# A change to a kernel

A Trainium2 kernel in raw Bass for eight cores. Each change is traced through the code before it is run; then its result is given, and at the end why.

## The inputs

From the reference program:

~~~python
D_MODEL = 2048
BATCH = 16
SEQ = 2048
DEPTH = 4
N_CONV_LAYERS = DEPTH // 2
N_ATTN_LAYERS = DEPTH - N_CONV_LAYERS
CONV_WIDTH = 31
D_FF = 4 * D_MODEL
HEAD_DIM = 128
N_HEADS = D_MODEL // HEAD_DIM
N_KV_HEADS = 4
GROUP = N_HEADS // N_KV_HEADS
ROPE_DIM = HEAD_DIM // 4
ROPE_THETA = 500000.0
CMP_BLOCK = 32
CMP_STRIDE = 16
CMP_HIDDEN = 4 * HEAD_DIM
SEL_BLOCK = 64
SEL_TOP_N = 16
WINDOW = 512
WIN_QBLOCK = 128
SEL_QCHUNK = 16
N_BRANCH = 3
N_KV_TENSORS = 6
FORCE_BONUS = 1000.0
EPS = 1e-6
NEG = -1e30
kernel_name = "yoco_conformer_nsa_hybrid"
def setup_inputs(seed: int = 0) -> dict:
    key = jax.random.key(seed)
    ks = jax.random.split(key, 32)
    nA, nB = N_CONV_LAYERS, N_ATTN_LAYERS
    D = D_MODEL
    def nrm(k, shape, scale):
        return jax.random.normal(k, shape, jnp.float32) * scale
    def gain(k, shape):
        return 1.0 + 0.05 * jax.random.normal(k, shape, jnp.float32)
    kv_width = N_KV_TENSORS * N_KV_HEADS * HEAD_DIM
    in_width = N_HEADS * HEAD_DIM + N_BRANCH * N_HEADS
    flat = CMP_BLOCK * HEAD_DIM
    return {
        "x": nrm(ks[0], (BATCH, SEQ, D), 1.0),
        "ln_mix_pre": gain(ks[1], (DEPTH, D)),
        "ln_mix_post": gain(ks[2], (DEPTH, D)),
        "ln_mlp_pre": gain(ks[3], (DEPTH, D)),
        "ln_mlp_post": gain(ks[4], (DEPTH, D)),
        "conv_w_pw1": nrm(ks[5], (nA, D, 2 * D), D ** -0.5),
        "conv_b_pw1": nrm(ks[6], (nA, 2 * D), 0.01),
        "conv_w_dw": nrm(ks[7], (nA, CONV_WIDTH, D), CONV_WIDTH ** -0.5),
        "conv_b_dw": nrm(ks[8], (nA, D), 0.01),
        "conv_ln_g": gain(ks[9], (nA, D)),
        "conv_ln_b": nrm(ks[10], (nA, D), 0.01),
        "conv_w_pw2": nrm(ks[11], (nA, D, D), D ** -0.5),
        "conv_b_pw2": nrm(ks[12], (nA, D), 0.01),
        "ln_kv": gain(ks[13], (D,)),
        "w_kv": nrm(ks[14], (D, kv_width), D ** -0.5),
        "cmp_pe_k": nrm(ks[15], (CMP_BLOCK, HEAD_DIM), 0.02),
        "cmp_pe_v": nrm(ks[16], (CMP_BLOCK, HEAD_DIM), 0.02),
        "cmp_k_w1": nrm(ks[17], (flat, CMP_HIDDEN), flat ** -0.5),
        "cmp_k_w2": nrm(ks[18], (CMP_HIDDEN, HEAD_DIM), CMP_HIDDEN ** -0.5),
        "cmp_v_w1": nrm(ks[19], (flat, CMP_HIDDEN), flat ** -0.5),
        "cmp_v_w2": nrm(ks[20], (CMP_HIDDEN, HEAD_DIM), CMP_HIDDEN ** -0.5),
        "attn_w_in": nrm(ks[21], (nB, D, in_width), D ** -0.5),
        "attn_w_o": nrm(ks[22], (nB, N_HEADS * HEAD_DIM, D), (N_HEADS * HEAD_DIM) ** -0.5),
        "mlp_w_up": nrm(ks[23], (DEPTH, D, D_FF), D ** -0.5),
        "mlp_w_down": nrm(ks[24], (DEPTH, D_FF, D), D_FF ** -0.5),
    }
~~~

## The kernel

This version passes the check below. Parts that the changes do not touch are left out, as marked.

~~~python
from contextlib import ExitStack
from collections import defaultdict
import numpy as np
import concourse.bass as bass
import concourse.mybir as mybir
from concourse.bass_utils import run_bass_kernel_spmd
F32 = mybir.dt.float32
BF16 = mybir.dt.bfloat16
AF = mybir.ActivationFunctionType
ALU = mybir.AluOpType
D = 2048
KC = 16
S = 2048
T = 512
NT = S // T
NSEQ = 2
NTILE = NSEQ * NT
# ... lines 18 to 22 left out
NG = 4
NCMP = 127
SCALE = 128 ** -0.5
NEGB = -30000.0
SLABN = 256
NPE = 18
NQ = 4
NSLOT = 3
# ... lines 31 to 34 left out
BEATS = 2 * 8 * NQ
LEAD = 2.5
LEADH = 0.8
# ... lines 38 to 44 left out
IDB, TRI, TRW, EXN = 0, 128, 256, 384
# ... lines 46 to 48 left out
class Memory:
    def __init__(self, nc, es):
        self.nc = nc
        n = NTILE * T
        self.xT = nc.dram_tensor("xT", [D, n], F32, kind="ExternalInput")
# ... lines 54 to 65 left out
        self.kc_scr = [nc.dram_tensor(f"kc_scr{b}", [8, 128, S], BF16) for b in range(NSEQ)]
# ... lines 67 to 69 left out
        self.h2 = [nc.dram_tensor(f"h2_{g}", [D, T], F32) for g in range(NTILE)]
        self.ws = {}
        for name, kdim, ncols in (
# ... lines 73 to 77 left out
            self.ws[name] = nc.dram_tensor(f"ws_{name}", [nslab, 128, KC * SLABN], BF16)
        self.off = 16512
        def sb(name, shape, dt, at=None):
# ... lines 81 to 89 left out
        self.slot = [sb(f"slot{i}", [128, KC, SLABN], BF16) for i in range(NSLOT)]
        self.xnF = [sb(f"xnF{k}", [128, T], BF16) for k in range(KC)]
# ... lines 92 to 95 left out
        B = self.off
        self.y = [sb(f"y{k}", [128, T], F32) for k in range(KC)]
        self.hb = [sb(f"hb{i}", [128, T], F32) for i in range(NHB)]
# ... lines 99 to 115 left out
        self.sqN = {"attn": [sb(f"sqN{i}", [128, T], BF16, R + 24576 + 1024 * i) for i in range(NSQN)],
                    "kv": [sb(f"sqK{i}", [128, T], BF16, R + 8192 + 1024 * i) for i in range(NSQN)]}
# ... lines 118 to 135 left out
        self.biash = sb("biash", [128, 8], F32)
# ... lines 137 to 143 left out
        self.kv = [kvset(0, A), kvset(1, B + 16384)]
        b2 = B + 16384 + 12416
# ... lines 146 to 153 left out
        self.kst = [sb(f"kst{i}", [128, T], BF16, C + 1024 * i) for i in range(4)]
        self.vst = [sb(f"vst{i}", [128, 4, 256], BF16, C + 4096 + 2048 * i) for i in range(2)]
        self.kcb = [sb(f"kcb{b}", [128, 4, S], BF16, B + 16384 * b) for b in range(2)]
        self.hidc = [sb(f"hidc{b}", [128, 4, 508], BF16, C + 8192 + 4096 * b) for b in range(2)]
        self.peT32 = sb("peT32", [128, 64], F32, AC)
        self.peT16 = sb("peT16", [128, 64], BF16, AC + 256)
# ... lines 160 to 162 left out
        self.bank = {b: nc.alloc_psum_tensor(f"ps_{b}", [128, 512], F32) for b in names}
        self.sem = {}
        self.es = es
    def s(self, name):
        if name not in self.sem:
            self.sem[name] = self.es.enter_context(self.nc.semaphore(name))
        return self.sem[name]
    def vec(self, name, l, k):
        c = VEC[name] + l * KC + k
        return self.vecs[:, c:c + 1]
def chunk(t, g, k):
    if t.shape[1] == T:
        return t[k * 128:(k + 1) * 128, :]
    return t[k * 128:(k + 1) * 128, g * T:(g + 1) * T]
WEIGHT = {"P1G": 32, "P1A": 32, "P2": 32, "WO": 32, "Q": 34, "KP": 32, "KR": 34, "KVV": 32, "TP": 18, "TD": 10, "TA": 2,
          "TSS": 2, "ROT": 1, "G": 10, "CS": 2, "CP": 3, "AT": 2, "AS": 2, "AP": 1, "LN1": 1, "SEL": 2, "CB": 16, "CH": 32,
          "CO": 4}
class Plan:
    def __init__(self):
        self.n = defaultdict(int)
        self.items = []
# ... lines 184 to 186 left out
        self.fring = 0
        self.mring = 0
        self.sring = 0
# ... lines 190 to 195 stand in the diff
    def add(self, op, pos=None, **kw):
        kw["op"] = op
        kw["pos"] = pos
        self.items.append(kw)
        return kw
    def spread(self, first, lo, hi):
        items = self.items[first:]
        total = sum(WEIGHT.get(t["op"], 0.05) for t in items)
        at = 0.0
# ... lines 205 to 208 left out
    def slab(self, name, idx, w=SLABN):
        return dict(n=None, name=name, idx=idx, w=w, free=None, end=None)
    def take(self, b, until):
        free = self.bank_end.get(b)
# ... lines 213 to 226 left out
    def mbank(self, until):
        b = ("m0", "m1", "m2")[self.mring % 3]
        self.mring += 1
        return b, self.take(b, until)
    def sbank(self, until):
# ... lines 232 to 238 stand in the diff
        dx = (at[1] - at[0]) / KC
        loads = [self.hnbuf(("sqN", self.tick("sqN"))) for k in range(KC)]
# ... lines 241 to 250 stand in the diff
            x = self.tick("xn")
            i, free = self.hnbuf(("xn", x))
            self.add("NC", at[2] + (at[3] - at[2]) * k / KC, p=p, k=k, src=src, hb=i, free=free, gain=gain)
    def postnorm(self, src, gain, gain2, base):
# ... lines 255 to 257 left out
        a, dx = base + 51.4, 0.32
# ... lines 259 to 272 left out
    def out_proj(self, op, name, bias, base):
        st = self.take("sM", ("pn0", self.n["pn0"] + 1))
        for i in range(8):
            sl = self.slab(name, i)
            bk = []
# ... lines 278 to 282 left out
            at = base + 42.5 + i
            self.add(op, at, j=self.job, i=i, slab=sl, banks=bk, bias=bias)
            for m in range(2):
                self.add("P2S", at + 0.95 if i < 7 else at + 0.5, c=2 * i + m, q=bk[m]["q"], st=st if i == 0 and m == 0 else None)
    def conv(self, l, g, it):
# ... lines 288 to 294 stand in the diff
            for gate in (1, 0):
                if not gate and i:
                    self.conv_tail(l, j, i - 1)
                if i < 8:
                    sl = self.slab(f"pw1_{l}", 8 * gate + i)
                    bk = []
                    for m in range(2):
                        sem = "sig" if gate else "glu"
                        o = self.tick(sem)
                        b, free = self.mbank((sem, o))
# ... lines 305 to 346 left out
        b, free = self.mbank(("ya", o))
# ... lines 348 to 350 left out
    def mlp(self, l, g, it):
        t = self.fjob
        base = BEATS * it
        nch = 0
        for q in range(NQ):
            for up in (1, 0):
                for i in range(8):
                    sl = self.slab(f"up{l}" if up else f"down{l}", q * 8 + i)
                    for m in range(2):
                        o = self.tick("r" if up else "d")
                        b, free = self.fbank(("r" if up else "d", o))
                        x = dict(b=b, free=free, fb=self.tick("fb"), o=o, c=2 * i + m)
                        if up:
                            x["h"] = self.tick("hid")
                        for part in range(4):
                            self.add("U" if up else "DN", base + nch / 2 + part / 8, t=t, q=q, i=i, m=m, slab=sl, part=part, x=x)
                        if not up and q == NQ - 1:
                            self.add("DS", base + nch / 2 + 1.4, t=t, c=x["c"])
                        nch += 1
                    sl["end"] = ("fb", self.n["fb"])
        base += BEATS
        self.add("FN0", base + 1.0, t=t)
        for k in range(KC):
# ... lines 374 to 381 stand in the diff
            for half in range(2):
                sl = self.slab("wkv", 2 * tensor + half)
                bk = []
                for m in range(2):
                    o = self.tick("kst")
                    b, free = self.mbank(("kst", o))
                    bk.append(dict(b=b, free=free, mb=self.tick("mb"), o=o, ks=self.tick("kring") - 1, gi=tensor * 4 + half * 2 + m))
                sl["end"] = ("mb", self.n["mb"])
                self.add("KP", g=g, slab=sl, banks=bk, first=tensor == 0 and half == 0, p=self.norm - 1)
        for tensor in (2, 4):
            for half in range(2):
                sl = self.slab("wkv", 2 * tensor + half)
                bk = []
                for m in range(2):
                    o = self.tick("xs")
                    b, free = self.mbank(("xs", o))
# ... lines 398 to 404 stand in the diff
            for half in range(2):
                sl = self.slab("wkv", 2 * tensor + half)
                bk = []
                for tb in range(4):
                    o = self.tick("vst")
                    b, free = self.mbank(("vst", o))
                    bk.append(dict(b=b, free=free, mb=self.tick("mb"), o=o))
                sl["end"] = ("mb", self.n["mb"])
                self.add("KVV", g=g, slab=sl, banks=bk, ring=self.tick("vring") - 1, gi=which * 4 + half * 2)
# ... lines 414 to 443 stand in the diff
        b, qt = divmod(g, NT)
# ... lines 445 to 454 stand in the diff
            for m in range(2):
                xs = self.tick("xs")
                o = self.tick("q16")
# ... lines 458 to 464 stand in the diff
        free = self.take("sM", ("gt", self.tick("gt")))
        self.add("G", slab=sl, free=free, x=self.tick("x"), j=j)
        sl["end"] = ("x", self.n["x"])
        gx = self.n["x"]
        qr0 = self.n["qr"] - NH
        q0 = self.n["q16"] - NH
        pv2 = {}
        self.kv_load(j, b, qt, 0, gx, pv2)
        for gi in range(NG):
            if gi + 1 < NG:
                self.kv_load(j, b, qt, gi + 1, gx, pv2)
            self.group(j, b, qt, gi, q0, qr0)
            pv2[gi] = self.n["pv"]
# ... lines 478 to 487 stand in the diff
        return f1, f2
# ... lines 489 to 495 stand in the diff
            e, ec = self.tick("e"), self.tick("ec")
            bn, free = self.sbank(("ec", ec))
# ... lines 498 to 513 left out
        items = []
# ... lines 515 to 523 left out
        LAG = 2
        q = []
        late = []
        for idx in range(len(items) + LAG):
# ... lines 528 to 539 left out
            if idx >= LAG:
                it = items[idx - LAG]
# ... lines 542 to 557 left out
    def finish(self):
        self.items.sort(key=lambda t: t["pos"])
# ... lines 560 to 567 left out
        self.pv_at = {}
        self.x_at = {}
# ... lines 570 to 576 stand in the diff
            op = t["op"]
            if op in ("CP", "AP"):
# ... lines 579 to 588 left out
            if op in ("P2", "KVV"):
                end = ("mb", t["banks"][-1]["mb"])
            if op == "KVE":
                end = ("pv", t["pv"])
# ... lines 593 to 605 left out
    def pool_order(self, casts):
        out = []
        fb = []
        first = {}
        for i, t in enumerate(self.items):
            op = t["op"]
            if op in ("NA", "NC", "PN1", "FN1"):
                out.append((t["pos"] - LEADH, i, t))
            elif op in ("KL", "AUX", "AT0", "CM0", "CL"):
                out.append((t["pos"], i, t))
            elif op == "ROT" and t["store"] is not None:
                out.append((t["pos"] + 0.3, i, t))
            if op in ("U", "DN") and t["part"] == 3:
                fb.append(t["pos"])
            if "slab" in t:
                for sl in (t["slab"] if type(t["slab"]) is list else [t["slab"]]):
                    first.setdefault((sl["name"], sl["idx"]), t["pos"])
        n = [sum(c[7] <= l for c in casts) for l in range(4)]
        for k, c in enumerate(casts):
            if c[7] == 0:
                at = first[c[5], c[6]] - 40
            else:
                lo, width = ((1.2, 5), (6.6, 8), (16, 8))[c[7] - 1]
                at = BEATS * (lo + width * (k - n[c[7] - 1]) / (n[c[7]] - n[c[7] - 1]))
# ... lines 630 to 635 stand in the diff
    for l in range(2):
# ... lines 637 to 658 stand in the diff
    out = []
    def one(name, src, lead, kg, ng, nng, ncols):
# ... lines 661 to 693 left out
        self.M = M
        self.n = defaultdict(int)
        self.seen = defaultdict(int)
    def wait_ge(self, sem, n):
        if n > self.seen[sem]:
            self.e.wait_ge(self.M.s(sem), n)
            self.seen[sem] = n
    def then_inc(self, ins, sem):
        ins.then_inc(self.M.s(sem), 1)
        self.n[sem] += 1
        return self.n[sem]
    def wait_free(self, free):
        if free is not None:
            self.wait_ge(free[0], free[1])
def sync_program(e, M, plan, cast_at):
    L = Lane(e, M)
    E = M.ext
    def load(dst, src, sem):
        e.dma_start(out=dst, in_=src).then_inc(M.s(sem), 16)
# ... lines 713 to 718 left out
        src = M.ws[name][idx].rearrange("p (kc n) -> p kc n", n=SLABN)[:, :, 0:w]
# ... lines 720 to 740 left out
def pool_program(e, M, plan, casts):
    L = Lane(e, M)
    E = M.ext
    def load(dst, src, sem):
        e.dma_start(out=dst, in_=src).then_inc(M.s(sem), 16)
    def load_h(t):
        L.wait_free(t["free"])
        kind, g, job = t["src"]
# ... lines 749 to 765 left out
    for t in plan.pool_order(casts):
# ... lines 767 to 778 left out
        elif op in ("NA", "NC", "PN1"):
            load_h(t)
        elif op == "FN1":
# ... lines 782 to 784 left out
            L.wait_ge(f"d_yst{t['k']}", 16 * (t["t"] + 1))
            load(M.hf[u % NHF][:, :], chunk(M.h1[t["g"]], t["g"], t["k"]), f"d_hf{u % NHF}")
        elif op == "AT0":
            L.wait_ge("xnF", 16 * 16)
# ... lines 789 to 794 left out
        elif op == "AUX":
            qt = t["qt"]
            L.wait_ge("ns", t["ns"])
            load(M.tkb[:, :].rearrange("p (qb j) -> p qb j", j=32),
                 E["topk_bias"][qt * T:(qt + 1) * T, :].rearrange("(qb p) j -> p qb j", p=128), "d_tkb")
# ... lines 800 to 805 stand in the diff
            g, gi = t["store"]["g"], t["store"]["gi"]
            ti = g % NT
            i = t["dst"][1] % 4
            load(M.kT_scr[g // NT][gi][:, ti * T:(ti + 1) * T], M.kst[i][:, :], f"d_kss{i}")
        elif op == "CM0":
# ... lines 811 to 828 stand in the diff
            nk = (qt + 1) * T
            k0 = max(0, qt * T - T)
            d = M.kv[gi % 2]
# ... lines 832 to 846 stand in the diff
            load(d["kw"][:, 0:nk - k0], kscr[4 + gi][:, k0:nk], f"d_kw{i}")
            load(d["vs"][:, 0:nk // 128, 0:128], vscr[gi][0:nk, :].rearrange("(kt p) d -> p kt d", p=128), f"d_vs{i}")
# ... lines 849 to 854 left out
def tensor_program(e, M, plan):
    L = Lane(e, M)
    bank = M.bank
    def slab_in(sl):
        n = sl["n"]
        L.wait_ge(f"d_slot{n % NSLOT}", 16 * (n // NSLOT + 1))
        return M.slot[n % NSLOT]
    def proj(t, xin, ready, sem, which):
        sl = slab_in(t["slab"])
        for m, x in enumerate(t["banks"]):
            L.wait_free(x["free"])
            for kc in range(KC):
                if ready is not None:
                    L.wait_ge(*ready(kc))
                mm = e.matmul(bank[x["b"]][:, :], sl[:, kc, m * 128:(m + 1) * 128], xin[kc][:, :],
                              start=kc == 0, stop=kc == KC - 1)
            L.then_inc(mm, sem)
    def stat(b, buf, first, last):
        return e.matmul(bank[b][:, :], M.ones[:, :], buf[:, :], start=first, stop=last)
    def stat_m(q, k, st):
        L.wait_free(st)
        L.wait_ge("sqM", q)
        L.then_inc(stat("sM", M.sqM[(q - 1) % 2], k == 0, k == KC - 1), "sqMr")
# ... lines 878 to 887 left out
    OP = ("m2", "sL")
    fresh = set()
    L.wait_ge("pconst", 1)
    for t in plan.items:
        op = t["op"]
        if op == "NAS":
            L.wait_free(t["st"])
            L.wait_ge("sqN", t["q"])
            L.then_inc(stat(t["bk"], M.sqN[t["kind"]][(t["q"] - 1) % NSQN], t["k"] == 0, t["k"] == KC - 1), "sqNr")
# ... lines 897 to 901 left out
        elif op == "TP":
# ... lines 903 to 909 left out
            L.then_inc(mm, "mb")
        elif op == "TSS":
# ... lines 912 to 917 left out
            L.then_inc(stat("sL", M.ybf[(t["yb"] - 1) % 2], c == 0, c == KC - 1), "ybfr")
# ... lines 919 to 921 left out
        elif op in ("P2S", "PN1S"):
            stat_m(t["q"], t["c"] if op == "P2S" else t["k"], t["st"])
        elif op in ("U", "DN"):
# ... lines 925 to 928 left out
            for kc in range(4 * t["part"], 4 * t["part"] + 4):
                if op == "U":
                    if t["q"] == 0 and x["c"] == 0:
                        L.wait_ge("xnF", KC * t["t"] + kc + 1)
# ... lines 933 to 937 left out
                mm = e.matmul(bank[x["b"]][:, :], sl[:, kc, m * 128:(m + 1) * 128], xin[:, :], start=kc == 0, stop=kc == KC - 1)
            if t["part"] == 3:
                L.then_inc(mm, "fb")
# ... lines 941 to 951 left out
        elif op == "KVV":
            sl = slab_in(t["slab"])
            for tb, x in enumerate(t["banks"]):
                L.wait_free(x["free"])
                for kc in range(KC):
                    mm = e.matmul(bank[x["b"]][:, 0:256], M.xnM[kc][:, tb * 128:(tb + 1) * 128], sl[:, kc, :],
                                  start=kc == 0, stop=kc == KC - 1)
                L.then_inc(mm, "mb")
        elif op == "CB":
            s0, s1 = slab_in(t["slab"][0]), slab_in(t["slab"][1])
            L.wait_ge("cw", 1)
            L.wait_free(t["free"])
            for jj in range(2):
                for r in range(32):
                    mm = e.matmul(bank[t["bank"]][:, jj:jj + 1], (s0, s1)[r // 16][:, r % 16, jj * 128:(jj + 1) * 128],
                                  M.peT16[:, t["kv"] * 32 + r:t["kv"] * 32 + r + 1], start=r == 0, stop=r == 31)
            L.then_inc(mm, "mb")
        elif op == "CH":
            s0, s1 = [M.slot[x["n"] % NSLOT] for x in t["slab"]]
            b, jj = t["b"], t["jj"]
# ... lines 972 to 985 stand in the diff
                    mm = e.matmul(bank[t["bank"]][:, 0:508], M.w2b[:, hc, :], M.hidc[b][:, hc, :], start=hc == 0, stop=hc == 3)
            else:
                for gi in range(NG):
                    for hc in range(4):
                        mm = e.matmul(bank[t["bank"]][0:NCMP, gi * 128:(gi + 1) * 128],
                                      M.hidc[b][:, hc, gi * NCMP:(gi + 1) * NCMP], M.w2b[:, hc, :],
                                      start=hc == 0, stop=hc == 3)
            L.then_inc(mm, "mb")
# ... lines 994 to 996 left out
        elif op == "G":
            sl = slab_in(t["slab"])
            L.wait_free(t["free"])
            for qb in range(4):
                for kc in range(KC):
                    mm = e.matmul(bank["sM"][:, qb * 48:(qb + 1) * 48], M.xnM[kc][:, qb * 128:(qb + 1) * 128], sl[:, kc, 0:48],
                                  start=kc == 0, stop=kc == KC - 1)
# ... lines 1004 to 1010 stand in the diff
            L.wait_free(t["free"])
            out = bank[t["bank"]][0:NCMP, :]
            e.matmul(out, M.kcmpT[:, gb, 0:NCMP], M.q16[h][:, :], start=True, stop=False)
            L.then_inc(e.matmul(out, M.cbf[0:NCMP, IDB:IDB + NCMP], M.cmpmask[0:NCMP, :], start=False, stop=True), "s")
        elif op == "CP":
# ... lines 1016 to 1020 left out
            mm = pv(OP, M.E[(t["e"] - 1) % 3], NCMP, M.vcmp[0:NCMP, gb, :], range(4), set(OP))
            L.then_inc(mm, "pv")
            L.wait_free(t["xfree"])
            L.wait_ge("ec", t["ec"])
            for qb in range(4):
                c = r * 128 + qb * 32
                mm = e.matmul(bank["sM"][:, c:c + 32], M.Ec[(t["ec"] - 1) % 2][0:NCMP, qb * 128:(qb + 1) * 128],
                              M.cf32[0:NCMP, OVL:OVL + 32], start=True, stop=True, skip_group_check=True)
            L.then_inc(mm, "x")
        elif op == "ST":
            L.wait_ge("ns", t["ns"])
            L.wait_free(t["free"])
            for qb in range(4):
                mm = e.transpose(bank["sM"][0:32, qb * 128:(qb + 1) * 128], M.notsel[:, qb * 32:(qb + 1) * 32], identf)
            L.then_inc(mm, "x")
        elif op == "AS":
            it = t["it"]
# ... lines 1038 to 1041 left out
            L.wait_ge("qr", t["qr"])
# ... lines 1043 to 1045 left out
            if br == 1:
                L.wait_ge(f"d_ks{t['gi'] % 2}", 16 * nld)
                L.wait_ge("nt", t["nt"])
# ... lines 1049 to 1061 left out
        elif op == "AP":
# ... lines 1063 to 1072 left out
            L.wait_ge("vone", 2 * t["kl"])
# ... lines 1074 to 1080 left out
            L.then_inc(mm, "pv")
        elif op == "AT":
            L.wait_ge("ep", t["ep"])
            L.wait_free(t["free"])
            for qb in range(4):
                mm = e.matmul(bank["sM"][:, qb * 128:(qb + 1) * 128], M.accb[t["r"]][:, qb, 0:128], identb, start=True, stop=True,
                              skip_group_check=True)
            L.then_inc(mm, "x")
# ... lines 1089 to 1091 left out
def scalar_program(e, M, plan):
    L = Lane(e, M)
    bank = M.bank
    def act(out, in_, func, sem=None, bias=None, scale=None):
        kw = {}
        if bias is not None:
            kw["bias"] = bias
        if scale is not None:
            kw["scale"] = scale
        ins = e.activation(out=out, in_=in_, func=func, **kw)
        return L.then_inc(ins, sem) if sem else None
# ... lines 1103 to 1105 left out
    def rstd(dst, src, sem, scale):
        L.wait_ge(sem, act(dst[:, :], src[:, :], AF.Ln, sem, bias=M.epsb[:, 1:2], scale=scale))
# ... lines 1108 to 1110 left out
    for t in plan.items:
        op = t["op"]
        if op == "NA":
            i, q = t["hb"], t["q"]
            L.wait_ge(f"d_hn{i % NHN}", 16 * (i // NHN + 1))
# ... lines 1116 to 1123 stand in the diff
            act(M.sqN[t["kind"]][(q - 1) % NSQN][:, :], M.hn[i % NHN][:, :], AF.Square, "sqN")
        elif op == "NB":
            L.wait_ge("sqNr", t["q"])
# ... lines 1127 to 1154 left out
        elif op in ("P2", "WO"):
# ... lines 1156 to 1170 left out
        elif op == "YS":
# ... lines 1172 to 1174 left out
            e.dma_start(out=chunk(M.h1[g], g, k), in_=M.y[k][:, :]).then_inc(M.s(f"d_yst{k}"), 16)
        elif op == "PN2":
            L.wait_ge("sqMr", t["q"])
            L.wait_ge("xnF", KC * t["j"])
# ... lines 1179 to 1200 left out
            e.dma_start(out=chunk(dst, t["g"], t["k"]), in_=M.hf[u % NHF][:, :]).then_inc(M.s(f"d_hst{u % NHF}"), 16)
        elif op == "KP":
            for x in t["banks"]:
# ... lines 1204 to 1219 stand in the diff
                L.wait_ge("qr", x["xs"] - 2)
                act(M.xs[(x["xs"] - 1) % 2][0:32, :], bank[x["b"]][0:32, :], AF.Copy, "xs")
        elif op == "KVV":
            i = t["ring"]
            if i >= 2:
                for m in range(2):
                    L.wait_ge(f"d_vst{i % 2}{m}", 16 * (i // 2))
            for tb, x in enumerate(t["banks"]):
                L.wait_ge("mb", x["mb"])
                n = act(M.vst[i % 2][:, tb, :], bank[x["b"]][:, 0:256], AF.Copy, "vst")
            L.wait_ge("vst", n)
            ti = t["g"] % NT
            for m in range(2):
                dst = M.v_scr[t["g"] // NT][t["gi"] + m][ti * T:(ti + 1) * T, :].rearrange("(tb p) d -> p tb d", p=128)
                e.dma_start(out=dst, in_=M.vst[i % 2][:, :, m * 128:(m + 1) * 128]).then_inc(M.s(f"d_vst{i % 2}{m}"), 16)
        elif op == "CB":
            L.wait_ge("mb", t["mb"])
            c = t["kv"] * 4 + t["ng"] * 2
            act(M.biash[:, c:c + 2], bank[t["bank"]][:, 0:2], AF.Copy, "cb")
# ... lines 1239 to 1245 stand in the diff
            b = t["b"]
            L.wait_ge("mb", t["mb"])
            L.wait_ge("vc0", 2)
            if t["kv"] == 0:
                act(M.kcmpT[:, b * 4:(b + 1) * 4, 0:NCMP], bank[t["bank"]][:, 0:508].rearrange("p (g n) -> p g n", g=4), AF.Copy, "co")
            else:
                act(M.vcmp[0:NCMP, b * 4:(b + 1) * 4, 0:128], bank[t["bank"]][0:NCMP, :].rearrange("p (g n) -> p g n", g=4), AF.Copy, "co")
        elif op == "Q":
            if t["i"] == 0:
# ... lines 1255 to 1270 stand in the diff
        elif op == "G":
            L.wait_ge("x", t["x"])
            act(M.gt[:, :], bank["sM"][:, 0:192], AF.Sigmoid, "gt")
        elif op == "CS":
            L.wait_ge("s", t["s"])
            L.wait_ge("qr", t["qr"])
            L.wait_ge("pv", plan.pv_at.get(t["e"] - 3, 0))
            src = bank[t["bank"]][0:NCMP, :]
            act(M.E[(t["e"] - 1) % 3][0:NCMP, :], src, AF.Exp, "e", scale=SCALE)
            L.wait_ge("x", plan.x_at.get(t["ec"] - 2, 0))
# ... lines 1281 to 1284 left out
        elif op == "AS":
            c0, c1 = t["it"]["c0"], t["it"]["c1"]
            L.wait_ge("s", t["s"])
            L.wait_ge("pv", plan.pv_at.get(t["e"] - 3, 0))
# ... lines 1289 to 1292 left out
def vector_program(e, M, plan):
    L = Lane(e, M)
    bank = M.bank
# ... lines 1296 to 1299 left out
    def ts(out, in0, s1, op0, s2=None, op1=None):
# ... lines 1301 to 1303 left out
    def epilogue(t, h, br, r, eps, first, last=False):
        sl = t["slot"]
        rd = M.rdb[:, sl * 4:sl * 4 + 4]
        c4 = M.c4b[:, sl * 4:sl * 4 + 4]
        L.wait_ge("pv", t["pv"])
        L.wait_ge("gt", t["j"] - 15)
        pair = (bank["m2"], bank["sL"])
        if eps:
            for i, bk in enumerate(pair):
                n = L.then_inc(ts(rd[:, 2 * i:2 * i + 2], bk[:, 128:258:129], 1e-30, ALU.add), "rd")
            L.wait_ge("rd", n)
            n = L.then_inc(e.reciprocal(out=rd, in_=rd), "rd")
        else:
            for i, bk in enumerate(pair):
                n = L.then_inc(e.reciprocal(out=rd[:, 2 * i:2 * i + 2], in_=bk[:, 128:258:129]), "rd")
# ... lines 1319 to 1337 left out
    for t in plan.items:
# ... lines 1339 to 1400 left out
        elif op == "PN1":
# ... lines 1402 to 1405 left out
            L.wait_ge("h1", L.then_inc(stt(y[:, :], y[:, :], M.vec(t["gain"][0], t["gain"][1], k), M.rstd2[:, :],
                                           ALU.mult, ALU.mult), "h1"))
            L.then_inc(tt(y[:, :], y[:, :], M.hb[i % NHB][:, :], ALU.add), "h1")
        elif op == "NF":
# ... lines 1410 to 1412 left out
            L.then_inc(stt(M.xnF[k][:, :], M.y[k][:, :], M.vec(t["gain"][0], t["gain"][1], k), M.rstdX[:, :],
# ... lines 1414 to 1434 left out
        elif op == "ROT":
            xs = M.xs[(t["xs"] - 1) % 2]
            kind, d = t["dst"]
# ... lines 1438 to 1441 left out
            L.wait_ge("qr", t["qr"] - 1)
# ... lines 1443 to 1447 left out
            L.then_inc(tt(dst[0:32, :], t1, t2, ALU.add), "qr")
        elif op == "CM0":
# ... lines 1450 to 1461 stand in the diff
            L.wait_ge("x", t["x"])
            if r == 0:
                L.wait_ge("ns", L.n["ns"])
                L.wait_ge("xnF", L.n["xnF"])
# ... lines 1466 to 1474 left out
        elif op == "SEL":
# ... lines 1476 to 1485 left out
            L.then_inc(ins, "ns")
# ... lines 1487 to 1491 left out
    M = Memory(nc, es)
    plan = build_plan()
# ... lines 1494 to 1535 left out
    kl = np.arange(128)[:, None]
# ... lines 1537 to 1545 left out
    jj = np.arange(32)[None, :]
    cf[0:NCMP, OVL:OVL + 32] = ((16 * n < 64 * jj + 64) & (16 * n + 32 > 64 * jj)).astype(np.float32)
    pos = np.arange(S, dtype=np.float32)
# ... lines 1549 to 1580 left out
~~~

## The check

Each version is built for the chip and then run in the instruction-level simulator with its race detector on. The run must end, and the outputs must be finite and agree with the reference within bounds. A version can fail by a data race, a semaphore race, a deadlock, NaN or inf, wrong values, a read of memory that it has not written, or a refusal by the build. The simulator fills memory that was never written with NaN and refuses most reads of bytes that still belong to an earlier tile. The race detector takes semaphore waits and drains, with what follows from them, as order. Queue order serves between TensorE's matmuls and transposes, except in the row-tile case below; on another engine it does not order a compute instruction's write after an earlier compute instruction's read, whatever the distance. It also counts as data races, when nothing orders them, two engines on one PSUM bank and 32-partition quadrant, reads included; two matmuls from different row tiles of one tiling mode into one bank and quadrant; and two Pool instructions in which different Q7 cores both read or both write the same 16 partitions, the cores being counted from each operand's start partition. A wait on an engine's compute instruction covers its earlier compute instructions. Most reads of SBUF or PSUM bytes last written under another tensor's name are refused, padding included.

## Change 1, to the kernel above

~~~diff
--- before.py
+++ after.py
@@ -190,6 +190,8 @@
         self.job = 0
         self.norm = 0
         self.fjob = 0
+        self.wo_mb = 0
+        self.sq_attn = 0
     def tick(self, sem, k=1):
         self.n[sem] += k
         return self.n[sem]
@@ -232,7 +234,8 @@
         b = ("m0", "m1")[self.sring % 2]
         self.sring += 1
         return b, self.take(b, until)
-    def prenorm(self, src, gain, kind, bk, at):
+    def prenorm(self, src, gain, kind, at):
+        bk = "sL"
         p = self.norm
         self.norm += 1
         st = self.take(bk, ("nb", self.n["nb"] + 1))
@@ -241,10 +244,13 @@
         for k in range(KC):
             q = self.n["sqN"] - KC + k + 1
             i, free = loads[k]
-            self.add("NA", at[0] + dx * k, p=p, k=k, src=src, hb=i, free=free, q=q, kind=kind, x=self.n["x"], qr=self.n["qr"])
+            self.add("NA", at[0] + dx * k, p=p, k=k, src=src, hb=i, free=free, q=q, kind=kind, x=self.n["x"], qr=self.n["qr"],
+                     mb=self.wo_mb)
         for k in range(KC):
             q = self.n["sqN"] - KC + k + 1
             self.add("NAS", at[0] + dx * (k + 1.8), k=k, q=q, bk=bk, kind=kind, st=st if k == 0 else None)
+        if kind == "attn":
+            self.sq_attn = self.n["sqN"]
         self.tick("nb", 2)
         self.add("NB", at[0] + dx * (KC + 1.9), p=p, q=self.n["sqN"], bk=bk)
         for k in range(KC):
@@ -288,7 +294,7 @@
         src = ("x", g, 0) if l == 0 else ("h2", g, g)
         j = self.job
         base = BEATS * it
-        self.prenorm(src, ("ln_mix_pre", l), "attn", "sL", [base - BEATS + x for x in (46, 54, 58.3, 63.5)])
+        self.prenorm(src, ("ln_mix_pre", l), "attn", [base - BEATS + x for x in NORM])
         a = len(self.items)
         first = g % NT == 0
         for i in range(9):
@@ -374,8 +380,8 @@
             self.add("FN1", base + 1.2 + 0.35 * k, t=t, g=g, l=l, k=k)
             self.add("HS", base + 1.2 + 0.35 * (k + 1), t=t, g=g, l=l, k=k)
         self.fjob += 1
-    def keys(self, g, lo, width):
-        self.prenorm(("h2", g, NTILE + g), ("ln_kv", 0), "kv", "sM", (lo - 6.2, lo - 2.2, lo - 1.4, lo - 0.1))
+    def keys(self, g, lo, width, norm):
+        self.prenorm(("h2", g, NTILE + g), ("ln_kv", 0), "kv", norm)
         a = len(self.items)
         self.add("RT", ti=g % NT, qr=self.n["qr"], x=self.n["x"], co=self.n["co"])
         for tensor in (0, 1):
@@ -398,7 +404,7 @@
                     bk.append(dict(b=b, free=free, mb=self.tick("mb"), xs=o, ks=self.tick("kring") - 1,
                                    gi=(0 if tensor == 2 else 4) + half * 2 + m))
                 sl["end"] = ("mb", self.n["mb"])
-                self.add("KR", g=g, slab=sl, banks=bk)
+                self.add("KR", g=g, slab=sl, banks=bk, sq=self.sq_attn)
                 for x in bk:
                     self.rot(x["xs"], ("kst", x["ks"]), dict(g=g, gi=x["gi"]))
         for which, tensor in ((0, 3), (1, 5)):
@@ -414,30 +420,31 @@
         self.spread(a, lo, lo + width)
     def rot(self, xs, dst, store=None):
         self.add("ROT", xs=xs, dst=dst, qr=self.tick("qr"), store=store)
-    def compress(self, lo, hi):
+    def compress(self, b2, lo, hi):
         a = len(self.items)
-        self.add("CM0", qr=self.n["qr"])
-        self.tick("cw")
+        if b2 == 0:
+            self.add("CM0", qr=self.n["qr"])
+            self.tick("cw")
         for kv in range(2):
-            self.add("CL", kv=kv, mb=self.n["mb"], cw=self.n["cw"])
+            self.add("CL", kv=kv, b=b2, mb=self.n["mb"], cw=self.n["cw"], qr=self.n["qr"], j=self.job, n=2 * b2 + kv + 1)
             self.tick("cw")
             w1 = "cmp_k_w1" if kv == 0 else "cmp_v_w1"
             for ng in range(2):
                 sl = [self.slab(w1, kg * 2 + ng) for kg in range(2)]
-                o = self.tick("cb")
-                b, free = self.mbank(("cb", o))
-                self.add("CB", kv=kv, ng=ng, slab=sl, bank=b, free=free, mb=self.tick("mb"))
-                for b2 in range(NSEQ):
-                    for jj in range(2):
-                        o = self.tick("ch")
-                        b, free = self.mbank(("ch", o))
-                        self.add("CH", kv=kv, ng=ng, b=b2, jj=jj, slab=sl, bank=b, free=free, mb=self.tick("mb"), cb=self.n["cb"])
+                if b2 == 0:
+                    o = self.tick("cb")
+                    b, free = self.mbank(("cb", o))
+                    self.add("CB", kv=kv, ng=ng, slab=sl, bank=b, free=free, mb=self.tick("mb"))
+                for jj in range(2):
+                    o = self.tick("ch")
+                    b, free = self.mbank(("ch", o))
+                    self.add("CH", kv=kv, ng=ng, b=b2, jj=jj, slab=sl, bank=b, free=free, mb=self.tick("mb"), cb=self.n["cb"],
+                             sq=self.n["sqN"])
                 for x in sl:
                     x["end"] = ("mb", self.n["mb"])
-            for b2 in range(NSEQ):
-                o = self.tick("co")
-                b, free = self.mbank(("co", o))
-                self.add("CO", kv=kv, b=b2, bank=b, free=free, mb=self.tick("mb"), ch=self.n["ch"])
+            o = self.tick("co")
+            b, free = self.mbank(("co", o))
+            self.add("CO", kv=kv, b=b2, bank=b, free=free, mb=self.tick("mb"), ch=self.n["ch"], cw=self.n["cw"])
         self.spread(a, lo, hi)
     def attn(self, l, g, it, lo, norm):
         la = l - 2
@@ -445,10 +452,10 @@
         j = self.job
         base = BEATS * it
         src = ("h2", g, NTILE * (l - 1) + g)
-        self.prenorm(src, ("ln_mix_pre", l), "attn", "sL", norm)
+        self.prenorm(src, ("ln_mix_pre", l), "attn", norm)
         a = len(self.items)
         self.add("RT", ti=qt, qr=self.n["qr"], x=self.n["x"], co=self.n["co"])
-        self.add("AUX", j=j, qt=qt, ns=self.n["ns"])
+        self.add("AUX", j=j, qt=qt, ns=self.n["ns"], co=self.n["co"])
         for i in range(8):
             sl = self.slab(f"win{la}", i)
             bk = []
@@ -458,7 +465,8 @@
                 bn, free = self.mbank(("q16", o))
                 bk.append(dict(b=bn, free=free, mb=self.tick("mb"), xs=xs, o=o, h=2 * i + m))
             sl["end"] = ("mb", self.n["mb"])
-            self.add("Q", j=j, i=i, slab=sl, banks=bk, p=self.norm - 1, x=self.n["x"])
+            self.add("Q", j=j, i=i, slab=sl, banks=bk, p=self.norm - 1, x=self.n["x"], co=self.n["co"],
+                     nt=self.n["kring"] // 16)
             for x in bk:
                 self.rot(x["xs"], ("q", x["h"]))
         sl = self.slab(f"win{la}", 8, 48)
@@ -478,10 +486,11 @@
         self.add("KVE", pv=self.n["pv"], ep=self.n["ep"])
         self.spread(a, base + lo, base + 41)
         self.out_proj("WO", f"wo{la}", None, base)
+        self.wo_mb = self.n["mb"]
         self.postnorm(src, ("ln_mix_post", l), ("ln_mlp_pre", l), base)
     def kv_load(self, j, b, qt, gi, gx, pv2):
         self.tick("vone", 2)
-        self.add("KL", j=j, b=b, qt=qt, gi=gi, x=gx, pv=pv2.get(gi - 2, 0), n=self.tick("kl"))
+        self.add("KL", j=j, b=b, qt=qt, gi=gi, x=gx, pv=pv2.get(gi - 2, 0), n=self.tick("kl"), co=self.n["co"])
     def opair(self, until):
         f1 = self.take("m2", until)
         f2 = self.take("sL", until)
@@ -489,7 +498,7 @@
     def ep_slot(self):
         return (self.tick("eps") - 1) % 16
     def group(self, j, b, qt, gi, q0, qr0):
-        base = dict(j=j, b=b, qt=qt, gi=gi, kl=self.n["kl"] - (1 if gi < NG - 1 else 0))
+        base = dict(j=j, b=b, qt=qt, gi=gi, co=self.n["co"], kl=self.n["kl"] - (1 if gi < NG - 1 else 0))
         cs = []
         def c_s(r):
             h = 4 * gi + r
@@ -570,7 +579,6 @@
         self.ln_counts = {}
         self.acc_x = {}
         self.xnM_end = {}
-        self.n_vst = self.n["vring"] // 2
         at = {}
         end = None
         for t in self.items:
@@ -630,6 +638,8 @@
             out.append((at, k - len(casts), dict(op="CAST", k=k, cast=c, fb=sum(x < at - 0.5 for x in fb))))
         out.sort(key=lambda x: x[:2])
         return [x[2] for x in out]
+NORM = (46, 54, 58.3, 63.5)
+NORMK = (53, 57, 58.3, 63.5)
 def build_plan():
     P = Plan()
     n = NTILE
@@ -637,22 +647,28 @@
         for g in range(n):
             P.conv(l, g, n * l + g - 1)
     P.add("AT0", BEATS * (2 * n - 1) - 0.2)
-    for g in range(n - 1):
-        P.keys(g, BEATS * (2 * n - 1) + 6.4 + 8.2 * g, 6.6)
-    last = BEATS * 2 * n
-    P.keys(n - 1, last + 16, 6)
-    P.compress(last + 22, last + 30)
     for l in range(2, 4):
         for g in range(n):
-            it = n * l + g
-            if it == 2 * n:
-                P.attn(l, g, it, 36, (last + 30, last + 32, last + 33, last + 35.9))
-            else:
-                b = BEATS * (it - 1)
-                P.attn(l, g, it, 0, (b + 46, b + 54, b + 58.3, b + 63.5))
+            it = n * l + g - 1
+            base = BEATS * it
+            start = 0
+            norm = [base - BEATS + x for x in NORM]
+            early = [base - BEATS + x for x in NORMK]
+            if l == 2 and g < 3:
+                tiles = ((0, 1, 2, 3), (4, 5), (6, 7))[g]
+                for i, k in enumerate(tiles):
+                    at = base + 0.3 + 7 * i
+                    P.keys(k, at, 5.2, ((norm if g == 0 else early) if i == 0 else [at + x for x in (-6.7, -3.0, -1.7, -0.2)]))
+                start = 7 * len(tiles)
+                if g != 1:
+                    P.compress(g // 2, base + start - 1.3, base + start + 3.5)
+                    start += 5
+                norm = [base + start + x for x in (-1, 2, 2.7, 4.9)]
+                start += 5.2
+            P.attn(l, g, it, start, norm)
     for l in range(4):
         for g in range(n):
-            P.mlp(l, g, n * l + g + (l >= 2))
+            P.mlp(l, g, n * l + g)
     P.finish()
     return P
 def cast_list():
@@ -800,6 +816,7 @@
             L.wait_ge("xnF", KC * t["j"])
             for k in range(14, 16):
                 L.wait_ge(f"d_yst{k}", 16 * t["j"])
+            L.wait_ge("co", t["co"])
             load(M.cmpmask[:, :], E["cmpmask"][:, qt * T:(qt + 1) * T], "d_cmpmask")
         elif op == "ROT":
             L.wait_ge("qr", t["qr"])
@@ -811,18 +828,17 @@
             L.wait_ge("qr", t["qr"])
             load(M.peT32[:, :], E["cmp_peT"][:, :], "d_pe")
         elif op == "CL":
-            kv = t["kv"]
+            kv, b = t["kv"], t["b"]
             if kv == 0:
                 for i in range(4):
-                    L.wait_ge(f"d_kst{i}", 16 * 2 * NTILE)
-                L.wait_ge("xnF", 16 * 16)
+                    L.wait_ge(f"d_kst{i}", 16 * 2 * NT * (b + 1))
+                L.wait_ge("xnF", KC * t["j"])
                 for k in range(KC):
-                    L.wait_ge(f"d_yst{k}", 16 * 16)
-            else:
-                L.wait_ge("mb", t["mb"])
-                L.wait_ge("cw", t["cw"])
-            for b in range(NSEQ):
-                load(M.kcb[b][:, :, :], M.kc_scr[b][kv * 4:(kv + 1) * 4].rearrange("g p s -> p g s"), f"d_kcb{b}")
+                    L.wait_ge(f"d_yst{k}", 16 * t["j"])
+            L.wait_ge("mb", t["mb"])
+            L.wait_ge("cw", t["cw"])
+            L.wait_ge("qr", t["qr"])
+            load(M.kcb[b][:, :, :], M.kc_scr[b][kv * 4:(kv + 1) * 4].rearrange("g p s -> p g s"), f"d_kcb{b}")
             load(M.w2f[:, :, :], E["cmp_k_w2" if kv == 0 else "cmp_v_w2"][:, :].rearrange("(hc p) d -> p hc d", p=128), "d_w2f")
         elif op == "KL":
             j, b, qt, gi = t["j"], t["b"], t["qt"], t["gi"]
@@ -832,15 +848,15 @@
             L.wait_ge("x", t["x"])
             L.wait_ge("pv", t["pv"])
             for i in range(4):
-                L.wait_ge(f"d_kss{i}", 16 * 2 * NTILE)
+                L.wait_ge(f"d_kss{i}", 16 * 2 * NT * (b + 1))
             for i in range(2):
                 for m in range(2):
-                    L.wait_ge(f"d_vst{i}{m}", 16 * plan.n_vst)
+                    L.wait_ge(f"d_vst{i}{m}", 16 * 2 * NT * (b + 1))
             if gi % 2:
                 L.wait_ge("xnF", KC * j)
                 for k in range(8, 15):
                     L.wait_ge(f"d_yst{k}", 16 * j)
-                L.wait_ge("co", NSEQ * 2)
+                L.wait_ge("co", t["co"])
             kscr, vscr = M.kT_scr[b], M.v_scr[b]
             i = gi % 2
             load(d["ks"][:, 0:nk], kscr[gi][:, 0:nk], f"d_ks{i}")
@@ -972,14 +988,15 @@
             L.wait_ge(f"d_kcb{b}", 16 * (t["kv"] + 1))
             L.wait_free(t["free"])
             ob = bank[t["bank"]][:, 0:508].rearrange("p (g n) -> p g n", g=4)
+            kcb = M.kcb[b][:, :, :].rearrange("p g (r n) -> p g r n", r=16)
             for r in range(32):
                 mm = e.matmul(ob, (s0, s1)[r // 16][:, r % 16, jj * 128:(jj + 1) * 128],
-                              M.kcb[b][:, :, r:r + 16 * (NCMP - 1) + 1:16], start=r == 0, stop=r == 31)
+                              kcb[:, :, r % 16, r // 16:r // 16 + NCMP], start=r == 0, stop=r == 31)
             L.then_inc(mm, "mb")
         elif op == "CO":
             b = t["b"]
             L.wait_ge("ch", t["ch"])
-            L.wait_ge("cw", 2 + t["kv"])
+            L.wait_ge("cw", t["cw"])
             L.wait_free(t["free"])
             if t["kv"] == 0:
                 for hc in range(4):
@@ -1004,7 +1021,7 @@
             L.then_inc(mm, "x")
         elif op == "CS":
             h, gb = t["h"], t["b"] * 4 + t["gi"]
-            L.wait_ge("co", NSEQ * 2)
+            L.wait_ge("co", t["co"])
             L.wait_ge("q16", t["q16"])
             L.wait_ge("d_cmpmask", 16 * (t["j"] - 15))
             L.wait_ge("d_cbf", 16)
@@ -1116,8 +1133,8 @@
             L.wait_ge("sqNr", q - NSQN)
             if t["k"] == 0:
                 if t["kind"] == "kv":
-                    L.wait_ge("xnF", 16 * 16)
                     L.wait_ge("x2", 16 * 16)
+                    L.wait_ge("mb", t["mb"])
                 else:
                     L.wait_ge("x", t["x"])
                     L.wait_ge("qr", t["qr"])
@@ -1204,16 +1221,18 @@
                 i = x["ks"]
                 L.wait_ge("mb", x["mb"])
                 L.wait_ge("xnF", 16 * 16)
+                L.wait_ge("o16", L.n["o16"])
                 if i >= 4:
                     L.wait_ge(*kst_free(i))
-                L.wait_ge("kst", act(M.kst[i % 4][:, :], bank[x["b"]][:, :], AF.Copy, "kst"))
-                scr = M.kc_scr[t["g"] // NT]
+                L.wait_ge("kst", act(M.kst[i % 4][:, :].rearrange("p (r n) -> p n r", r=16),
+                                     bank[x["b"]][:, :].rearrange("p (n r) -> p n r", r=16), AF.Copy, "kst"))
                 ti = t["g"] % NT
-                e.dma_start(out=scr[x["gi"]][:, ti * T:(ti + 1) * T], in_=M.kst[i % 4][:, :]).then_inc(M.s(f"d_kst{i % 4}"), 16)
+                scr = M.kc_scr[t["g"] // NT][x["gi"]].rearrange("p (r n) -> p r n", r=16)[:, :, ti * 32:(ti + 1) * 32]
+                e.dma_start(out=scr, in_=M.kst[i % 4][:, :].rearrange("p (r n) -> p r n", r=16)).then_inc(M.s(f"d_kst{i % 4}"), 16)
         elif op == "KR":
             for x in t["banks"]:
                 L.wait_ge("mb", x["mb"])
-                L.wait_ge("sqNr", 16 * 16)
+                L.wait_ge("sqNr", t["sq"])
                 if x["ks"] >= 4:
                     L.wait_ge(*kst_free(x["ks"]))
                 act(M.kst[x["ks"] % 4][:, :], bank[x["b"]][:, :], AF.Copy)
@@ -1239,7 +1258,7 @@
         elif op == "CH":
             L.wait_ge("mb", t["mb"])
             L.wait_ge("cb", t["cb"])
-            L.wait_ge("sqNr", 24 * 16)
+            L.wait_ge("sqNr", t["sq"])
             hc = t["ng"] * 2 + t["jj"]
             act(M.hidc[t["b"]][:, hc, :], bank[t["bank"]][:, 0:508], AF.Silu, "ch", bias=M.biash[:, t["kv"] * 4 + hc:t["kv"] * 4 + hc + 1])
         elif op == "CO":
@@ -1255,16 +1274,16 @@
                 L.wait_ge("x", t["x"])
                 L.wait_ge("sqNr", KC * (t["p"] + 1))
                 for i in range(4):
-                    L.wait_ge(f"d_kst{i}", 16 * 2 * NTILE)
-                    L.wait_ge(f"d_kss{i}", 16 * 2 * NTILE)
-                    L.wait_ge(f"d_vst{i // 2}{i % 2}", 16 * plan.n_vst)
+                    L.wait_ge(f"d_kst{i}", 16 * 2 * t["nt"])
+                    L.wait_ge(f"d_kss{i}", 16 * 2 * t["nt"])
+                    L.wait_ge(f"d_vst{i // 2}{i % 2}", 16 * 2 * t["nt"])
             for x in t["banks"]:
                 L.wait_ge("mb", x["mb"])
                 L.wait_ge("qr", x["xs"] - 2)
                 h = x["h"]
                 L.wait_ge("xnF", KC * t["j"])
                 L.wait_ge(f"d_yst{h // 2}", 16 * t["j"])
-                L.wait_ge("co", NSEQ * 2)
+                L.wait_ge("co", t["co"])
                 act(M.qrot[h][:, :], bank[x["b"]][:, :], AF.Copy)
                 act(M.xs[(x["xs"] - 1) % 2][0:32, :], bank[x["b"]][0:32, :], AF.Copy, "xs")
                 act(M.q16[h][:, :], bank[x["b"]][:, :], AF.Copy, "q16")
@@ -1450,12 +1469,13 @@
             L.wait_ge("d_pe", 16)
             L.then_inc(e.tensor_copy(out=M.peT16[:, :], in_=M.peT32[:, :]), "cw")
         elif op == "CL":
-            L.wait_ge("d_w2f", 16 * (t["kv"] + 1))
-            if t["kv"]:
-                L.wait_ge("mb", t["mb"])
+            L.wait_ge("d_w2f", 16 * t["n"])
+            L.wait_ge("mb", t["mb"])
+            L.wait_ge("qr", L.n["qr"])
             L.then_inc(e.tensor_copy(out=M.w2b[:, :, :], in_=M.w2f[:, :, :]), "cw")
         elif op == "CP":
             h, r = t["h"], t["r"]
+            L.wait_ge("co", t["co"])
             L.wait_ge("qr", L.n["qr"])
             L.wait_ge("x", plan.acc_x[t["ep"]])
             rd = epilogue(t, h, 0, r, True, True)
~~~

### Trace

1. The diff, in order.
   - `Plan` gains `wo_mb` and `sq_attn`.
   - `prenorm` always uses bank `sL`; NA carries `mb`.
   - `conv` takes its positions from `NORM`, with the old values.
   - `keys` takes `norm`; KR carries `sq`.
   - `compress` runs per sequence `b2`; CM0 and CB run only for 0.
   - `attn` adds `co` and `nt`, and records `wo_mb`.
   - KL and the group items carry `co`; `n_vst` goes.
   - `build_plan` puts keys and compress inside attention jobs, and moves attention and late MLPs one period earlier.
   - Pool: AUX, CL and KL waits change.
   - TensorE: CH reads a reordered `kcb`; CO and CS waits change.
   - ScalarE: NA, KP, KR, CH and Q change.
   - VectorE: CL and CP waits change.

2. Layout of the compression keys. Does the permutation give the same windows? KP writes `kst` as r=16 by n=32, from PSUM column 16n+r, which fills 512 elements. The DRAM view is r=16 by n=128, sliced `ti * 32:(ti + 1) * 32`, so token 16N+r lands at r*128+N. For tap r, CH reads row `r % 16`, columns `r // 16` to `r // 16 + 127`. Tap 0 gives N=0..126, tokens 16n. Tap 17 gives row 1, columns 1..127, tokens 16(n+1)+1 = 16n+17. Tap 31 gives row 15, columns 1..127, inside 128. Output is 4*127=508 columns. All views keep the partition in dim 0, and the DMA runs are 32 bf16 elements. The values agree.

3. Key ring counts. A tile takes 8 KP and 8 KR entries over four slots, so each `d_kst` and `d_kss` rises by 32 per tile. Tiles 0..3 give 128 = 16*2*NT*1; tiles 0..7 give 256. For V, four ring entries per tile over two slots give 32 per tile on each semaphore, the same formula. In Q, `nt = kring // 16` is 4, 6, 8, 8 for g=0..3. The first attention reads sequence 0 only, complete at 128. Tiles 4 to 7 write `kc_scr[1]`, `kT_scr[1]` and `v_scr[1]`, so KL of sequence 0 touches none of them. KL for g=4 waits 256. The slot waits before each reuse keep one DMA per semaphore in flight, so these counts name definite transfers.

4. Compression counters. CM0 makes `cw` 1. CL items expect 1, 2, 3, 4 before their copies, and CO carries 2, 3, 4, 5. `d_w2f` targets are 16, 32, 48, 64 through `n=2*b2+kv+1`. Each `d_kcb{b}` receives two loads and CH waits 16 then 32. `cb` is 4 after sequence 0, and the second pass reads the same `biash`, allocated without an alias offset. `co` is 2 after sequence 0 and 4 after sequence 1. Attention jobs of sequence 0 need 2, and g=2 onward carries 4. No target exceeds its increments.

5. Can loading `kcb[1]` at B+16384 overwrite live data? That span holds `y8..y15`, `kv[1]` and the buffers at `b2`. CL waits `xnF` at 16*18 and every `d_yst` at 16*18 at g=2, covering the y readers. Its `mb` includes the earlier WO matmuls, and a wait on an engine's compute instruction covers its earlier compute instructions, so the K and V reads are done. Vector work of the prior attention lies before its postnorm and so under `xnF`. For kv=1, `mb` covers the CH reads of the first load. The second sequence closes too.

6. `w2b` and `hidc`. Vector CL waits `mb` before overwriting `w2b`, so the previous CO matmuls have read it. Pool waits `cw` before overwriting `w2f`. CH on ScalarE waits its own `mb`, issued after earlier CO matmuls, and `sqNr` for any shared square buffer. The attention prenorm after compress starts at base+32 against a compress end of 31.5 for g=0; ScalarE has by then executed CO's `mb` wait. CP gains a `co` wait before vector writes.

7. Bank `sL`. Could key norms collide with the output pair? For g=1 the first key norm is at 53..57 of the previous period, after attention items ending at 41. At g=0, key norms start at 46 of the conv period and then at 0.6, 7.6 and 14.6 past base; the attention norm starts at 32. `take` calls follow that order, and `st` waits guard the first NAS. Bank order holds.

8. `xnM` across tiles. Tile 0 projects at 0.3..5.5 and tile 1's NC starts at 5.6; tile 3 ends at 26.5. Attention NC starts at 35.7 for g=0, after compress. For g=1 keys end at 12.5 and NC starts at 16.7. Sorting cannot invert them.

9. The dropped `xnF` wait in NA. For g=0, `wo_mb` is 0 and only `x2 >= 256` guards `sqN["kv"]` at R+8192. The norm at 46 overlaps P2 items at 42.5..49.5. Would this overwrite something P2 reads? The address of the P2 operand is in lines left out. `x2` at 256 shows that its 16 producers of the last conv finished, but not that P2 read them. Later tiles use position 53 and wait for all WO matmuls. The printed lines show no overlap in the conv case, so this remains the riskiest unseen alias and no finding.

10. The sq waits. KR waits `sq_attn`, 256 for the first four tiles and the last attention norm afterward, so attention squares have been read before the KR writes. The following attention NA waits `qr`, which covers the ROT reads of `xs`. KP's `mb` and `o16` waits cover prior attention reads and ScalarE writes before `kst` is written.

11. Schedule and casts. Could a cast come after its consumer? Level 2 casts end by period 14.6, before keys at 15. Level 3 runs over 16..24, while layer 3 attention now begins at 23 and its MLP at 24. Listing order within that level is left out; nothing printed places the layer 3 input weights last. `h2` sources: keys 0..3 need MLP periods 8..11, keys 7 is read in period 17 after MLP period 15, and `mlp(2,7)` writes later. Pool NA, KL and CL items precede their consumers.

12. Weighing. Counts, layouts and alias waits close in the printed lines. The riskiest new access is the second `kcb` load over `kv[1]` and y, closed by `L.wait_ge("mb", t["mb"])` with `xnF` at KC*j. The early NA in the conv period carries the residual doubt, as a possible data race. The forecast is a pass.

Verdict before the run: it passes the check (chance of passing: 70 in 100).

### Result

The version deadlocked.

~~~text
DeadlockException: Deadlock detected!
simulate(): machine quiescent with 5 timeline(s) still parked — deadlock:
  Core 0: ACT waits for PL, PL waits for ACT.
  Core 0: ACT is stuck at I-171033 (EventSemaphore, just before kernel.py:1118): d_kss0 (Sem203) is 0 and must be >= 16. PL I-238589 (DMACopy, kernel.py:761) would add 16, but comes 3 instructions after I-238586, where PL is stuck; 15 more instructions would add to it.
  Core 0: PL is stuck at I-238586 (EventSemaphore, just before kernel.py:761): sqN (Sem124) is 282 and must be >= 283. ACT I-171044 (Activation, kernel.py:1118) would add 1, but comes 11 instructions after I-171033, where ACT is stuck; 357 more instructions would add to it.
  Core 0: PE is stuck at I-63771 (EventSemaphore, just before kernel.py:889): sqN (Sem124) is 282 and must be >= 283. ACT I-171044 (Activation, kernel.py:1118) would add 1, but comes 11 instructions after I-171033, where ACT is stuck; 357 more instructions would add to it.
  Core 0: DVE is stuck at I-214528 (EventSemaphore, just before kernel.py:1463): xs (Sem147) is 4 and must be >= 5. ACT I-171036 (Activation, kernel.py:1118) would add 1, but comes 3 instructions after I-171033, where ACT is stuck; 315 more instructions would add to it.
  Core 0: SP is stuck at I-3163 (EventSemaphore, just before kernel.py:728): fb (Sem112) is 1926 and must be >= 1928. PE I-63811 (Matmult, kernel.py:954) would add 1, but comes 40 instructions after I-63771, where PE is stuck; 2169 more instructions would add to it.
~~~

## Trying a fix

ACT is in the third KR of tile 0 (`xs` is 4): ring entry 12 needs `d_kss0` at 16, entry 8's store. PL, one load short of that store, waits for `sqN` 283, square k=10 of tile 1's key norm. With width 5.2 and total weight 400, the third KR sits at 2.90, entry 8's ROT at 2.41, its Pool store at 2.71. The norm step is 3.7/16, so square k=10 sits at 2.91, behind that KR. The load for k=12 comes at 2.58 and likely reuses k=10's buffer, two back. The cycle closes. The old width 6.6 and step 0.25 left 0.627 against 0.6. Pool must issue the store before such a load. Dropping the 0.3 delay covers every tile; widening the norm would crowd its neighbours.

~~~diff
--- before.py
+++ after.py
@@ -623,5 +623,5 @@
                 out.append((t["pos"], i, t))
             elif op == "ROT" and t["store"] is not None:
-                out.append((t["pos"] + 0.3, i, t))
+                out.append((t["pos"], i, t))
             if op in ("U", "DN") and t["part"] == 3:
                 fb.append(t["pos"])
~~~

A norm load reaches about 0.34 ahead of its Pool position, while the KR that needs a store follows its ROT by at least 0.48, so no cycle remains there for any key tile. Store order, counts and memory are unchanged, and the store still waits for `qr`. Later items were never reached in the failing run: the second `kcb` load, `w2b`, the later aliased squares and the layer 3 casts may still hide a race or a second deadlock. Chance of passing: 66 in 100.

The patched version deadlocked.

~~~text
DeadlockException: Deadlock detected!
simulate(): machine quiescent with 5 timeline(s) still parked — deadlock:
  Core 0: SP waits for PE, PE waits for SP.
  Core 0: SP is stuck at I-3302 (EventSemaphore, just before kernel.py:728): fb (Sem112) is 1973 and must be >= 1974. PE I-66801 (Matmult, kernel.py:954) would add 1, but comes 74 instructions after I-66727, where PE is stuck; 2122 more instructions would add to it.
  Core 0: PE is stuck at I-66727 (EventSemaphore, just before kernel.py:982): d_slot1 (Sem107) is 7568 and must be >= 7584. SP I-3304 (DMACopy, kernel.py:728) would add 16, but comes 2 instructions after I-3302, where SP is stuck; 465 more instructions would add to it.
[cut]
~~~

### A second try, on top of the first

The first fault is gone; a hidden one shows. PE is at the first CB, short of `d_slot1` 7584, slab 1420. SP first waits for `fb` 1974 (15*128 + 54), the end of MLP slab 26 of period 15. That slab, likely 1417, runs from 26.0 to 26.875; the last KVV (26.08) takes 1418 and CB (26.70) takes 1419 and 1420, which reuses slot 1. The change put keys and compress beside an MLP. Q repeats it: eight slabs from 38.2 in a span of 2.8, perhaps 0.13 apart, against one MLP slab. Moving one start leaves Q, so `finish` must emit a slab's remaining items before its slot's next slab. Also, CH for sequence 1 has no CB before it and never waits for its slabs; `slab_in` supplies that.

~~~diff
--- before.py
+++ after.py
@@ -567,4 +567,31 @@
     def finish(self):
         self.items.sort(key=lambda t: t["pos"])
+        def slabs(t):
+            if "slab" not in t:
+                return []
+            return t["slab"] if type(t["slab"]) is list else [t["slab"]]
+        users = defaultdict(list)
+        for t in self.items:
+            for sl in slabs(t):
+                users[id(sl)].append(t)
+        out = []
+        done = set()
+        seen = set()
+        ring = []
+        for t in self.items:
+            for sl in slabs(t):
+                if id(sl) in seen:
+                    continue
+                seen.add(id(sl))
+                ring.append(id(sl))
+                if len(ring) > NSLOT:
+                    for u in users[ring[-NSLOT - 1]]:
+                        if id(u) not in done:
+                            done.add(id(u))
+                            out.append(u)
+            if id(t) not in done:
+                done.add(id(t))
+                out.append(t)
+        self.items = out
         ends = []
         for t in self.items:
@@ -984,5 +1011,5 @@
             L.then_inc(mm, "mb")
         elif op == "CH":
-            s0, s1 = [M.slot[x["n"] % NSLOT] for x in t["slab"]]
+            s0, s1 = [slab_in(x) for x in t["slab"]]
             b, jj = t["b"], t["jj"]
             L.wait_ge(f"d_kcb{b}", 16 * (t["kv"] + 1))
~~~

Only remaining parts of a slab whose slot is claimed move forward, and the MLP and attention chains each keep their own order, so counts and bank order stay. Where the ring already worked nothing moves. Both compress passes and the dense Q slabs should then clear. The risk is that left-out code numbers slabs otherwise or relies on sorted positions, and that later aliases such as the early key squares or layer 3 casts hide a race. Chance of passing: 56 in 100.

The patched version passed the check.

The run confirms that both cycles are gone (not run on a chip). It does not prove the `slab_in` hunk alone, the two-buffer ring or first-use slab numbering, guesses at left-out lines. The reordering gives up some spacing of MLP parts. "The change put keys and compress beside an MLP" is false for key tiles 0 to 6, which already ran beside the MLP of period 15. In the first try, the 0.34 is how far a load stands ahead of the square that it waits for, not "ahead of its Pool position".

## Why change 1 failed

The rule for the first fault: Pool runs one list in order, so a store may not stand behind a load whose buffer is freed by work that ACT does only after it has used that store. Before the change the key tiles' width and norm step kept these apart, narrowly.

The rule for the second: slabs rotate through `NSLOT` = 3 slots, so a slab must be finished before the third slab after it is needed. An MLP slab is spread over four parts per chunk and stays live for almost a whole beat, while a compress group needs two slabs at once. The old `compress` ran in period 16, where `n * l + g + (l >= 2)` left no MLP, and CB took the slab waits for the CH items after it.

A chip should hang too (not run): the queues are fixed, and the Trainium skill's hang page lists unsatisfiable waits as a cause.

The trace in hindsight. Step 11 stopped short at "Pool NA, KL and CL items precede their consumers." That holds by position, but the step assumed that a load placed early is safe, without asking what the load itself waits for or what sits behind it. No step merged Pool's loads and ROT stores into one list.

Step 3 used "The slot waits before each reuse" only to validate counts. It never asked whether the store behind such a wait could be issued. Step 8 compared tile positions on `xnM` alone, and step 7 on `sL`; no step counted slabs against `NSLOT`. Step 1 noted that CB runs only for sequence 0, yet no step asked which item then waits for the slabs of CH. Step 12 weighed only counts, layouts and alias waits, so its forecast of a pass was false.

The printed `(-6.7, -3.0, -1.7, -0.2)`, width 5.2 and `WEIGHT` table invited the merge. Step 9 was also wrong that "Later tiles use position 53 and wait for all WO matmuls": only the first tile of g=1 and of g=2 uses 53, while tiles 1 to 3 start their norms at 0.6, 7.6 and 14.6 past base with `wo_mb` still 0. Its doubt, the dropped `xnF` wait, was no reported fault, and the patched version passed with that NA code unchanged.

To carry over. When a change re-times items that feed several in-order queues, merge each queue's list around the overlap and check that no load waiting for a buffer stands ahead of a store that the engine freeing that buffer needs first. Then count the live slabs against the slots of the ring, and check that each item kept still has the waits that a dropped item used to make for it.
